# A change to a kernel

A Trainium2 kernel in Tile. Each change is traced through the code before it is run; then its result is given, and at the end why.

## The inputs

From the reference program:

~~~python
D_MODEL = 1024
BATCH = 1
SEQ = 256
DEPTH = 2
CHUNK = 64
N_META = 16
N_PAD = CHUNK - N_META
N_MIXERS = 2
RMS_EPS = 1e-6
L2_EPS = 1e-6
GDN_QK_HEADS = 8
GDN_V_HEADS = 16
GDN_HEAD_DIM = 128
GDN_CONV = 4
GDN_KEY_DIM = GDN_QK_HEADS * GDN_HEAD_DIM
GDN_VAL_DIM = GDN_V_HEADS * GDN_HEAD_DIM
GDN_QKV_DIM = 2 * GDN_KEY_DIM + GDN_VAL_DIM
GDN_IN = GDN_QKV_DIM + GDN_VAL_DIM + 2 * GDN_V_HEADS
ML_HEADS = 4
ML_QK_DIM = 128
ML_V_DIM = 256
ML_GATE_CAP = 15.0
ML_QK_TOT = ML_HEADS * ML_QK_DIM
ML_V_TOT = ML_HEADS * ML_V_DIM
ML_IN = 2 * ML_QK_TOT + 2 * ML_V_TOT + 2 * ML_HEADS
FFN_DIM = 2816
FFN_CONV = 3
N_GDN_LAYERS = (DEPTH + 1) // 2
N_ML_LAYERS = DEPTH // 2
DEPTH_2 = 1
MEM_LEN = 256
CHUNK_2 = 128
SG_GROUPS = 8
SG_GROUP_DIM = 64
SG_WIDTH = SG_GROUPS * SG_GROUP_DIM
MLA_HEADS = 8
MLA_NOPE = 64
MLA_ROPE = 32
MLA_V = 64
MLA_QK = MLA_NOPE + MLA_ROPE
MLA_Q_RANK = 384
MLA_KV_RANK = 256
MLA_WIDTH = MLA_HEADS * MLA_V
MEM_HEADS = 4
MEM_HEAD_DIM = 128
N_BRANCH = 3
def setup_inputs(seed=0):
    out = dict(first_inputs(seed))
    for name, value in second_inputs(seed + 1).items():
        if name != "x":
            out[name + "_2"] = value
    return out
def setup_inputs(seed=0):
    import zlib
    import numpy as np
    out = dict(_drawn_inputs(seed))
    spreads = {}
    factors = {'ffn_conv_b': 4.093,
     'ffn1_norm_2': 5.904,
     'mix_norm_2': 5.487,
     'b_gate_2': 8.0,
     'sg_ln_g_2': 22.352,
     'sg_ln_b_2': 47.763,
     'sg_b_2': 3.609,
     'mla_cq_norm_2': 8.0,
     'mla_ckv_norm_2': 8.0,
     'mla_q_norm_2': 8.0,
     'mla_k_norm_2': 8.0,
     'mem_norm_2': 8.0,
     'mem_q_norm_2': 8.0,
     'mem_k_norm_2': 8.0,
     'ffn2_norm_2': 6.057}
    for name, (base, spread) in spreads.items():
        noise = np.random.default_rng([zlib.crc32(name.encode()), seed]).standard_normal(out[name].shape)
        drawn = base * np.exp(spread * noise) if base else spread * noise
        out[name] = __import__('jax').numpy.asarray(drawn.astype(out[name].dtype))
    for name, factor in factors.items():
        out[name] = (out[name] * factor).astype(out[name].dtype)
    return out
~~~

## The kernel

This version passes the check below. Parts that the changes do not touch are left out, as marked.

~~~python
from contextlib import ExitStack
import numpy as np
import concourse.bass as bass
import concourse.tile as tile
from concourse import mybir
F32 = mybir.dt.float32
F32R = mybir.dt.float32r
BF16 = mybir.dt.bfloat16
F16 = mybir.dt.float16
I32 = mybir.dt.int32
AF = mybir.ActivationFunctionType
ALU = mybir.AluOpType
AX = mybir.AxisListType
PSUM = bass.MemoryType.PSUM
D = 1024
# ... lines 16 to 18 left out
KD = D // 128
# ... lines 20 to 49 left out
    same = i // 16 == j // 16
# ... lines 51 to 67 left out
SM_BUFS = {"y": 4, "rstd": 1, "rstd2": 1, "sg0": 1, "sg1": 1, "ma0": 1, "mb0": 1, "mc0": 1, "ssq": 1, "nwv": 1, "nwa": 1}
NW = (0, 1, 1)
# ... lines 70 to 73 left out
        self.on = False
        self.v = None
    def set(self, v=None):
        self.on, self.v = True, v
class Threads:
# ... lines 79 to 85 left out
        self.on = False
# ... lines 87 to 104 left out
    def note(self, key, outs, ins, n, ahead=False):
        a, b = self.COST[key]
        t = max([self.ready(x, key) for x in ins], default=0.0)
# ... lines 108 to 111 left out
        for x in ins:
# ... lines 113 to 115 left out
    def add(self, gens, first=True):
# ... lines 117 to 120 left out
        self.live = new + self.live if first else self.live + new
    def run(self, gens):
        self.on = True
        self.live = [[g, []] for g in gens]
# ... lines 125 to 144 left out
        self.on = False
# ... lines 146 to 168 left out
class Kern:
    def __init__(self, ctx, tc, ins, out):
# ... lines 171 to 180 left out
        self.i = ins
# ... lines 182 to 193 left out
        self.mid = None
# ... lines 195 to 228 left out
    def bank(self, tag, shape, name):
        t = self.pb.tile(list(shape), F32, tag=tag, name=name)
# ... lines 231 to 236 left out
    def tt(self, out, a, b, op, eng=None):
        (eng or self.V).tensor_tensor(out, a, b, op)
    def stt(self, out, a, s, b, op0, op1):
        return self.V.scalar_tensor_tensor(out, a, s, b, op0, op1)
# ... lines 241 to 245 left out
    def act(self, out, in_, func, **k):
        inst = self.A.activation(out, in_, func, **k)
        if self.ordered and func not in (AF.Copy, AF.Identity, AF.Square, AF.Abs):
            self.order(inst)
        return inst
    def split(self, h, l, src):
        self.A.copy(h, src)
        self.tt(l, src, h.bitcast(F32), ALU.subtract)
    def pv(self, c):
        return self.pvt[:, c:c + 1]
    def rsqrt_small(self, shape, src, n, eps, P=128, tag="rq_y"):
# ... lines 257 to 259 left out
        self.ts(v[:P], src, 1.0 / n, ALU.mult, eps, ALU.add)
        self.ts(y[:P].bitcast(I32), v[:P].bitcast(I32), -0.5, ALU.mult, 1597463007.0, ALU.add)
        for _ in range(3):
            self.stt(a[:P], y[:P], -0.5, y[:P], ALU.mult, ALU.mult)
            self.tt(a[:P], a[:P], v[:P], ALU.mult)
            self.stt(y[:P], a[:P], 1.5, y[:P], ALU.add, ALU.mult)
        return y
    def log1p_exp_neg_abs(self, shape, x):
        if self.lane == "u0":
            n = shape[1] * shape[2]
            t, s, q, p = (x[:, m * n:(m + 1) * n].rearrange("p (a b) -> p a b", a=shape[1]) for x in (
                self.ring("tl", "lp", (128, 256)) for _ in range(2)) for m in range(2))
        else:
            t, s, q, p = (self.tiny(shape, f"lp_{n}") for n in "tsqp")
        self.act(t[:], x, AF.Abs)
        self.act(t[:], t[:], AF.Exp, scale=-1.0)
        self.ts(s[:], t[:], 2.0, ALU.add)
        self.V.reciprocal(s[:], s[:])
        self.tt(s[:], s[:], t[:], ALU.mult)
        self.tt(q[:], s[:], s[:], ALU.mult)
        self.ts(p[:], q[:], 2.0 / 17, ALU.mult)
        for k in range(7, 0, -1):
            self.stt(p[:], p[:], 2.0 / (2 * k + 1), q[:], ALU.add, ALU.mult)
        self.stt(p[:], p[:], 2.0, s[:], ALU.add, ALU.mult)
        return p
    def wload(self, w, k0, nk, c0, nc_, pieces=1, late=None, own=None, eng=None):
        key = w.tensor.name, k0, c0
        if key in self.ready:
            return self.ready.pop(key)
        tile = own or (lambda name, dt: (self.p_raw if name == "wraw" else self.p_hl).tile(
            [128, nk, nc_], dt, tag=name, name=name))
        r = tile("wraw", F32)
        self.A.ahead = self.V.ahead = self.G.ahead = True
        h, l = tile("wh", F32R), tile("wl", F32R)
        self.SY.dma_start(
            r[:], w[k0 * 128:(k0 + nk) * 128, c0:c0 + nc_].rearrange("(k p) c -> p k c", p=128))
        self.nload = getattr(self, "nload", 0) + 1
        every = POOL_EVERY[self.seg]
        if eng is not None:
            pass
        elif not self.ordered or self.mixing or self.nload <= self.near_load or every and self.nload % every == 0:
            eng, pieces = self.nc.gpsimd if self.ordered or self.mixing else self.G, 2
        else:
            eng = self.V
        sub = [(slice(k, k + nk // pieces), slice(None)) for k in range(0, nk, nk // pieces)] if nk >= pieces else [
            (slice(None), slice(c, c + nc_ // pieces)) for c in range(0, nc_, nc_ // pieces)]
        inst = self.A.copy(h[:], r[:])
        def low():
            for a, b in sub:
                eng.tensor_tensor(l[:, a, b], r[:, a, b], h[:, a, b].bitcast(F32), ALU.subtract)
        if late is None:
            low()
        else:
            if self.ordered:
                self.order(inst)
            late.append(low)
        self.A.ahead = self.V.ahead = self.G.ahead = False
        return h, l
    def linear(self, *args):
        for _ in self.linear_g(*args):
            pass
    def linear_g(self, w, c0, ncols, K, X, N, fn, ps=None):
        nm = ncols // 128
        ps = ps or [self.ps((128, N)) for _ in range(nm)]
        step = 1024 // ncols
        for k0 in range(0, K, step):
            nk = min(step, K - k0)
            h, l = self.wload(w, k0, nk, c0, ncols)
            for m in range(nm):
                c = slice(m * 128, m * 128 + 128)
                for k in range(nk):
                    x = X[k0 + k]
                    if isinstance(x, Event):
                        yield x
                        x = x.v
                    xh, xl = x
                    last = k0 + k == K - 1
                    yield [xl]
                    self.mm(ps[m][:], h[:, k, c], xh, k0 + k == 0, False)
                    self.mm(ps[m][:], h[:, k, c], xl, False, False)
                    self.mm(ps[m][:], l[:, k, c], xh, False, last)
        for m in range(nm):
            fn(m, ps[m][:])
    def linears_g(self, jobs, K, X, N, ready=None):
# ... lines 344 to 353 stand in the diff
            both = list(enumerate(ps))
            for part in [both] if k0 + 4 < K else [both[:2], both[2:]]:
                for k in range(4):
                    xh, xl = X[k0 + k]
                    yield [xl]
                    for j in range(3):
                        for n, p in part:
                            w = hl[n // 2][j == 1]
                            c = slice(n % 2 * 128, n % 2 * 128 + 128)
                            self.mm(p[:], w[:, k, c], xl if j == 2 else xh, k0 + k == j == 0, k0 + k == K - 1 and j == 2)
        if ready:
            yield ready
        for n, p in enumerate(ps):
            jobs[n // 2][2](n % 2, p[:])
    def linear_t(self, w, c0, ncols, K, X, spans, outs):
        step = min(K, 1024 // ncols)
        for k0 in range(0, K, step):
            nk = min(step, K - k0)
            h, l = self.wload(w, k0, nk, c0, ncols)
            for (o, P), out in zip(spans, outs):
                for k in range(nk):
                    xh, xl = (x[:, o:o + P] for x in X[k0 + k])
                    last = k0 + k == K - 1
                    self.mm(out, xh, h[:, k, :], k0 + k == 0, False)
                    self.mm(out, xl, h[:, k, :], False, False)
                    self.mm(out, xh, l[:, k, :], False, last)
    def setup(self):
        nc, i = self.nc, self.i
        self.tc.keep_in_program_order(nc.scalar.preload_act_table_set("exp_and_others"))
        self.c = self.cst([128, NKEEP], name="cc")
        x = i["x"][0]
        self.xt = [[self.hslot((128, 512), F32, "xt") for _ in range(2)] for t in range(3)]
        hf = [slice(n * 512, n * 512 + 512) for n in range(2)]
        for n in range(2):
            self.A.dma_start(self.xt[2][n][0:16], x[240:256, hf[n]])
            self.SY.dma_start(self.xt[1][n][:], x[112:240, hf[n]])
        for n in range(2):
            self.A.dma_start(self.xt[0][n][0:16], i["meta_tokens"][:, hf[n]])
            self.SY.dma_start(self.xt[0][n][16:128], x[0:112, hf[n]])
        self.norms = self.row_load(self.SY, [(i["norm_w"].rearrange("l s (k p) -> (l s k) p", p=128), 64)])
        self.eye = self.cst([128, 128], name="eye")
        self.ident = self.eye[:]
        self.G.memset(self.eye[:], 0.0)
        self.G.affine_select(out=self.eye[:], in_=self.eye[:], compare_op=ALU.not_equal, fill=1.0, base=0,
                             pattern=[[-1, 128]], channel_multiplier=1)
        self.tri = self.c[:, CTRI:CTRI + 128]
        self.zero = self.cst([128, 512], BF16, name="zero")
        self.G.memset(self.zero[:], 0.0)
        self.ones = self.cst([128, 128], name="ones")
        self.G.memset(self.ones[:], 1.0)
        self.eps = self.cst([128, 1], name="epst")
        self.G.memset(self.eps[:], EPS)
        self.pvt = self.cst([128, NVEC], name="pvt")
        self.identb = self.cst([128, 128], BF16, name="identb")
        self.G.tensor_copy(self.identb[:], self.ident)
        self.identh = self.cst([128, 128], F16, name="identh")
        self.G.tensor_copy(self.identh[:], self.ident)
        self.SY.dma_start(self.c[:], i["consts"][:, 0:NKEEP])
        self.selr = self.cst([96, 48 + 4], F32R, name="selr")
        self.G.tensor_copy(self.selr[:], self.c[:96, CSEL:CSEL + 52])
        self.negb = self.cst([128, 4, 128], BF16, name="negb")
        self.low = self.cst([128, 1, 128], BF16, name="low")
        self.lvl = self.cst([128, 4, 2, 128], mybir.dt.uint8, name="lvl")
        self.al = self.cst([128, 16], name="al")
        self.db = self.cst([128, 16], name="db")
    def masks(self):
        i = self.i
        self.SY.dma_start(self.al[:], i["gdn_a_log"].to_broadcast([128, 16]))
        self.SY.dma_start(self.db[:], i["gdn_dt_bias"].to_broadcast([128, 16]))
        self.convs = self.row_load(self.SY, [(i["gdn_conv_w"][0].rearrange("j (c p) -> (j c) p", p=128), 128)])
        for c, dst in ((CNEG, self.negb[:]), (CLV, self.low[:]), (CLV + 128, self.lvl[:, :, 1]), (CLVT, self.lvl[:, :, 0])):
            n = dst.shape[1]
            t = self.vslot((128, n, 128), F32, "ctmp")
            self.SY.dma_start(t[:], i["consts"][:, c:c + n * 128].rearrange("p (a b) -> p a b", a=n))
            self.G.tensor_copy(dst, t[:])
    def row_load(self, q, parts, r=None):
        if r is None:
            r = self.p_s.tile([128, 128], F32, tag="vrow", name="vrow", bufs=2)
        o = 0
        for ap, m in parts:
# ... lines 434 to 471 left out
    def order(self, inst):
        self.tc.stamp_issue_order_token(getattr(inst, "ins", inst), "table")
# ... lines 474 to 488 left out
    def colsum(self, parts, N, tag="pc0"):
        p = self.bank(tag, (128, N), "rsp")
        for n, x in enumerate(parts):
            yield [x]
            self.mm(p[:], self.ones[:], x, n == 0, n == len(parts) - 1)
        return p
    def rstd(self, r, x, n, newton=True):
        v, a = (self.sm(r.shape[1], name=t, tag=t)[:] for t in ("nwv", "nwa"))
        self.act(r, x, AF.Ln, scale=1.0 / n, bias=self.eps[:, 0:1])
        self.act(r, r, AF.Exp, scale=-0.5)
        if newton:
            self.ts(v, x, -0.5 / n, ALU.mult, -0.5 * EPS, ALU.add)
        if not newton:
            return
        self.tt(a, r, r, ALU.mult)
        self.tt(a, a, v, ALU.mult)
        self.stt(r, a, 1.5, r, ALU.add, ALU.mult)
    def xslots(self, N=T):
        xs = []
        for k in range(KD):
            t = self.p_x.tile([128, 2, T], F32R, tag="x", name="xhl")
            xs.append((t[:, 0, :N], t[:, 1, :N]))
        return xs
    def accumulate(self, acc, m, sq):
        if m == 0:
            return
        if m < KD - 1:
            self.tt(acc[0], acc[0], sq, ALU.add)
        else:
            acc.append(sq)
    def square(self, acc, m, x, N, tag):
        if m == 0:
            t = self.sm(N, "acc", f"{tag}0")
            acc.append(t[:])
        else:
            t = self.sm(N, "sq", f"{tag}1")
        self.act(t[:], x, AF.Square)
        self.accumulate(acc, m, t[:])
    def normed(self, src, wcol, r, N, before=lambda k: None):
        X = self.xslots(N)
        for k in range(KD):
            before(k)
            y = self.sm(N, "xn", "y")
            self.stt(y[:], src[k], self.pv(wcol + k), r[:], ALU.mult, ALU.mult)
            self.split(X[k][0], X[k][1], y[:])
        return X
    def token_scale(self, acc, N, done):
        yield self.part_done
        p = yield from self.colsum_end(0, acc[1])
        r = self.r = self.sm(N, "rstd", "rstd")
        self.rstd(r[:], p[:], D, NW[2])
        yield [r[:], "pc0"]
        p = self.bank("pc0", (128, 2, 128), "rtp")
        for t in range(2):
            self.tr(p[:, t, :], r[:, t * 128:t * 128 + 128])
        rt = self.rt = self.cst([128, 2], name="rtok", tag="al")
        self.V.tensor_copy(rt[:], p[:, :, 0])
        done.set()
    def sumsq(self, go, then):
        yield go
        yield ["pc0"]
        p = self.bank("pc0", (128, T), "rsp")
        self.by_rows(p, self.ss[:, 0, :], self.p_b1.tile([128, 4, 128], F32, tag="msq", name="rd", bufs=2))
        c = self.ssq = self.sm(T, "ssq", "ssq")
        self.V.tensor_copy(c[:], p[:])
        yield from then()
    def ffn_loads(self, w):
        return [(w, 0, 4, 0, 256), (w, 0, 4, FF, 256), (w, 4, 4, 0, 256)]
    def mix_begin(self, src, N):
        self.mw = [self.cslot((128, 2, T), F32, "mw") for _ in range(4)]
        self.macc, self.mcross, self.mwacc = [], [], []
        self.msrc = src
    def mix_tile(self, m, ps, wcol, N):
        if m == 3:
            self.half.set()
        if m == 5:
            self.table("natural_log_exp_and_others")
        w = self.mw[m // 2][:, m % 2, :N]
        self.square(self.macc, m, ps, N, "ma")
        self.act(w, ps, AF.Copy, scale=self.pv(wcol + m))
        self.square(self.mwacc, m, w, N, "mb")
        t = self.sm(N, "cross", "mc0" if m == 0 else "mc1")
        self.tt(t[:], self.msrc[m], w, ALU.mult)
        if m == 0:
            self.mcross.append(t[:])
        else:
            self.accumulate(self.mcross, m, t[:])
        if m == KD - 2:
            self.th.add([self.early([self.macc], N)])
    def prefetch(self, loads, late=None, eng=None):
        for w, *a in loads:
            self.ready[w.tensor.name, a[0], a[2]] = self.wload(w, *a[:4], late=late, own=a[4] if a[4:] else None, eng=eng)
    def warm(self, n, x):
        p = self.bank("pb0", (128, T), "warm")
        for _ in range(n):
            yield [x]
            self.mm(p[:, :x.shape[1]], self.ones[:], x)
    def mix_end(self, src, wcol, N, loads=(), late=1, full=True):
        late = len(loads) - late
        self.prefetch(loads[:late])
# ... lines 589 to 596 stand in the diff
            t = (self.hslot if full else self.xslot)(dt=F32R, name="xr")
            raw.append((t[:, 0, :N], t[:, 1, :N]))
        if N == T:
            yield from self.warm(5, self.macc[0])
        c = self.ssq[:, T - N:]
        r2 = self.r = self.sm(N, "rstd2", "rstd2")
        u = self.sm(N, "sqn", "y")
        w = [self.mw[k // 2][:, k % 2:k % 2 + 1, :N] for k in range(2)] + [self.mw[n][:, :, :N] for n in (1, 2, 3)]
        s2 = [self.hst[:, k:k + n, T - N:] for k, n in ((0, 1), (1, 1), (2, 2), (4, 2), (6, 2))]
        def residual(n):
            self.tt(w[n], w[n], r[:, None, :].to_broadcast([128, w[n].shape[1], N]), ALU.mult)
# ... lines 608 to 614 stand in the diff
        with self.tc.manual_schedule(engines={mybir.EngineType.DVE, mybir.EngineType.Activation}):
            self.rstd(r[:], pm[:], D, NW[0])
            self.seg += 1
            self.near_load = 0
            residual(0)
            high(0)
            residual(1)
            high(1)
            low(0)
            residual(2)
            high(2, 3)
            low(1)
            wlow = []
            self.prefetch(loads[late:], wlow, self.V)
            residual(3)
            high(4, 5)
            low(2, 3)
            for f in wlow:
                f()
            residual(4)
# ... lines 635 to 646 stand in the diff
    def scaled_operand(self, src, wcol, N):
        X = []
        for k, (h, l) in enumerate(self.xslots(N)):
            y = self.sm(N, "xn", "y")
            self.stt(y[:], src[k], self.pv(wcol + k), self.r[:], ALU.mult, ALU.mult)
            self.split(h, l, y[:])
            X.append((h, l))
            yield X
    def scaled(self, p, N=S):
        y = self.sm(N, "py")
        self.tt(y[:], p, self.r[:], ALU.mult)
        return y[:]
    def embed(self):
        self.hst = self.cst([128, KD, T], name="hst")
        self.hs = [self.hst[:, k, :] for k in range(KD)]
        f = self.xt
        ss = self.cst([128, 2, 3], name="ss0")
        st = self.tiny([128, 2, 6], "ss1")
        mv = self.tiny([128, 2], "ss2")
        w = self.i["gdn_w_in"][0]
        X = self.xslots()
        def prefetch(*a):
            late = []
            self.ready[w.tensor.name, a[0], a[2]] = self.wload(w, *a, eng=self.V, late=late)
            return late
        with self.tc.manual_schedule(engines={mybir.EngineType.DVE}):
            self.V.memset(ss[:], 1.0)
            self.V.memset(ss[:, 1, 1:2], 0.0)
            for t in (2, 0):
                for n in range(2):
                    P = TT[t][1]
                    junk = self.vslot((128, 512), F32, "junk")
                    self.act(junk[:P], f[t][n][:P], AF.Square, accum_out=ss[:P, n, t:t + 1])
            for n in range(2):
                self.V.bn_stats(st[:, n, :], f[1][n][:])
            self.lane = "u1"
            p = self.plane("warm", (128, 512))
            for _ in range(35):
                self.mm(p[:], self.zero[:, :128], self.zero[:])
            self.lane = None
            self.V.bn_aggr(mv[:], st[:])
            self.stt(ss[:, 0, 1:2], mv[:, 0:1], mv[:, 0:1], mv[:, 1:2], ALU.mult, ALU.add)
            self.ts(ss[:, 0, 1:2], ss[:, 0, 1:2], float(D), ALU.mult)
            self.tt(ss[:, 0, :], ss[:, 0, :], ss[:, 1, :], ALU.add)
            self.ss = ss
            r = self.rsqrt_small([128, 3], ss[:, 0, :], D, EPS)
            rd = self.vslot((128, 3, 128), F32, "rd")
            for t, (o, P) in enumerate(TT):
                self.ts(rd[:P, t, :P], self.ident[:P, :P], r[:P, t:t + 1], ALU.mult)
            self.columns(self.norms, 0)
            low = {1: prefetch(0, KD, 6144, 32), 3: prefetch(0, 4, 1024, 256), 6: prefetch(4, 4, 1024, 256)}
            self.masks()
            for k in range(KD):
                self.lane = k % 4
                p = self.plane("xp", (128, T))
                for t, (o, P) in enumerate(TT):
                    self.mm(p[:, o:o + P], f[t][k // 4][:P, (k % 4) * 128:(k % 4) * 128 + 128], rd[:P, t, :P], t == 0, True)
                self.act(X[k][0], p[:], AF.Copy, scale=self.pv(k))
                self.stt(X[k][1], p[:], self.pv(k), X[k][0].bitcast(F32), ALU.mult, ALU.subtract)
                for fn in low.get(k, ()):
                    fn()
            self.lane = None
        self.th.add([self.residual()])
        return X
    def residual(self):
        for k in range(KD):
            yield [f"p{k % 4}", 10.0 + 1.0 * k]
            self.lane = k % 4
            p = self.plane("trx", (128, T))
            for t, (o, P) in enumerate(TT):
                self.tr(p[:, o:o + P], self.xt[t][k // 4][:P, (k % 4) * 128:(k % 4) * 128 + 128], P)
            self.A.copy(self.hs[k], p[:])
    def by_rows(self, p, r, d):
        for t, (o, P) in enumerate(TT):
            self.ts(d[:P, t, :P], self.ident[:P, :P], r[:P, t:t + 1], ALU.mult)
            self.mm(p[:, o:o + P], self.ones[:P], d[:P, t, :P], t == 0, True)
    def row_product(self, w, c0, ncols, X, p, own=None):
        h, l = self.wload(w, 0, KD, c0, ncols, own=own)
        for k, (xh, xl) in enumerate(X):
            yield [xl]
# ... lines 727 to 729 left out
    def gdn_gates(self, X):
# ... lines 731 to 752 left out
        self.stt(g[:], ax, 0.0, l[:, :, 16:32], ALU.max, ALU.add)
        self.stt(g[:], g[:], -1.0, al[:, None, :].to_broadcast([128, 3, 16]), ALU.mult, ALU.mult)
        self.stt(lb[:], bx, 0.0, l[:, :, 0:16], ALU.min, ALU.subtract)
# ... lines 756 to 785 left out
        for n, (src, sgn) in enumerate(((Pq, 1.0), (G, 1.0), (G, -1.0))):
            if n < 2:
                self.A.copy(hi[:], src[:])
                self.V.tensor_copy(st[:, :, n * 32:n * 32 + 16], hi[:].bitcast(F32))
                self.tt(st[:, :, n * 32 + 16:n * 32 + 32], src[:], hi[:].bitcast(F32), ALU.subtract)
# ... lines 791 to 803 left out
    def conv4(self, ps, ct, out):
        w = lambda j: self.pv(PV_GC + j * 32 + ct)
# ... lines 806 to 808 left out
        self.act(y[:], ps, AF.Copy, scale=w(3))
        for s in (1, 2, 3):
            self.stt(y[:, s:], x[:, :T - s], w(3 - s), y[:, s:], ALU.mult, ALU.add)
# ... lines 812 to 816 left out
        else:
            self.stt(out, th[:], 1.0, y[:], ALU.add, ALU.mult)
# ... lines 819 to 829 left out
    def unit_kq(self, x, c):
# ... lines 831 to 843 left out
        for h in range(n):
            self.act(kq[:, h, :], p[:, h, :], AF.Copy, scale=r[:, h:h + 1])
# ... lines 846 to 856 left out
    def wy_inverse(self, B, n, top):
# ... lines 858 to 876 left out
        while 2 * s <= top:
# ... lines 878 to 883 left out
            self.act(Y[:], yp[:], AF.Copy, scale=-1.0)
# ... lines 885 to 906 left out
        self.stt(Z[:], z[:], -1.0, idb, ALU.mult, ALU.add)
        yield [Z[:], Rm, f"p{lane}"]
        self.lane = lane
        r2 = self.plane("r2p")
        for h in range(n):
            self.mm(r2[:, h, :], Z[:, h, :], Rm[:, h, :], True, True)
        R2 = self.lslot("t", "R2")
        self.tt(R2[:], r2[:], Rm, ALU.add)
# ... lines 915 to 932 left out
    def gdn_pre(self, q, c, kqT, v):
# ... lines 934 to 951 left out
        for h in range(2):
            self.act(bv[:, h, :], vp[:, h, :], AF.Copy, scale=self.beta[:, c, h0 + h:h0 + h + 1])
        return BA, bv
    def gdn_core(self, q, c, kq, kqT, BA, bv, ss, state_of):
# ... lines 956 to 960 left out
        if c:
# ... lines 962 to 969 left out
            for h in range(2):
                self.stt(vi[:, h, :], ks[:, 0, h, :], self.cbg[:, h0 + h:h0 + h + 1], bv[:, h, :], ALU.mult, ALU.add)
            for h in range(2):
                self.act(on[:, h, :], ks[:, 1, h, :], AF.Copy, scale=self.eg[:, h0 + h:h0 + h + 1])
# ... lines 974 to 986 left out
        def state():
# ... lines 988 to 991 left out
            if c:
                for h in range(2):
                    self.stt(S_[:, h, :], S_[:, h, :], self.gt[:, h0 + h:h0 + h + 1], sp[:, h, :], ALU.mult, ALU.add)
# ... lines 995 to 1021 left out
    def gdn_tail_pre(self):
# ... lines 1023 to 1061 left out
        for e in range(2):
            self.act(bv[:, e, :], vp[:, e, :], AF.Copy, scale=cb[:, e, 1:2])
# ... lines 1064 to 1111 left out
    def gdn(self, X):
# ... lines 1113 to 1124 left out
        on, zs, ot, Y = {}, [], [], []
# ... lines 1126 to 1196 left out
        def split(n, c):
            h, l = Y[n]
            self.act(h[:, :, c], zs[n][:, :, c], AF.Copy, scale=gw[:, 0:1])
            self.stt(l[:, :, c], zs[n][:, :, c], gw[:, 0:1], h[:, :, c].bitcast(F32), ALU.mult, ALU.subtract)
        def gating():
            for n in range(8):
# ... lines 1203 to 1205 left out
                if n == 0:
                    self.ts(gw[:], self.pv(PV_GDN), 0.5, ALU.mult)
# ... lines 1208 to 1214 left out
        self.th.add([lane(n) for n in range(4)] + [first_chunks(), second_chunks(), gating()])
# ... lines 1216 to 1224 left out
    def gdn_z(self, X, n):
        z = (self.hslot if n < 6 else self.vslot)(name="zs")
        def gate(m, p):
            th = self.sm(name="zth", tag="th")
            self.act(th[:], p, AF.Tanh, scale=0.5)
            self.stt(z[:, m, :], th[:], 1.0, p, ALU.add, ALU.mult)
        yield from self.linear_g(self.i["gdn_w_in"][0], 4096 + n * 256, 256, KD, X, T, gate)
        return z
    def project_out(self, w, Y, nk, N, tile_fn, then=None):
# ... lines 1234 to 1243 left out
    def conv_ffn(self, X, l, N, lead):
        raw, todo = X
# ... lines 1246 to 1249 left out
        def conv(p, ct):
            y = self.sm(NO, "fy")
            w = lambda j: self.pv(base + j * 44 + ct)
            self.act(y[:], p[:, lead:], AF.Identity, scale=w(2), bias=w(3))
            for s in (1, 2):
                if lead:
                    self.stt(y[:], p[:, lead - s:N - s], w(2 - s), y[:], ALU.mult, ALU.add)
                else:
                    self.stt(y[:, s:], p[:, :N - s], w(2 - s), y[:, s:], ALU.mult, ALU.add)
            return y
        Y = []
        for c in range(KF // 2):
# ... lines 1262 to 1273 left out
            x = raw if c < 3 else X
# ... lines 1275 to 1277 left out
            else:
                for c0, fn in ((c * 256, gate), (FF + c * 256, up)):
                    ps = [self.bank(b, (128, N), "ps") for b in ("pc0", "pc1")] if c == 1 and fn is gate else None
# ... lines 1281 to 1292 left out
    def ml_gates(self, X, done):
# ... lines 1294 to 1322 left out
        self.stt(lf[:], ga[:, :, 4:8], 0.0, l[:], ALU.min, ALU.subtract)
# ... lines 1324 to 1354 left out
    def ml_head(self, h, q, k, v, og, nw, N, Y, done):
        bank = ("pc0", "pc1", "pc2", "pb0")[h]
# ... lines 1357 to 1428 left out
        for a, b, ts in ((0, 256, (0, 1)), (256, T, (2,))):
# ... lines 1430 to 1436 left out
            self.stt(y[:, :, lo:b], og[:, :, lo:b], 1.0, p[:, :, lo - a:], ALU.add, ALU.mult)
        for m in range(2):
            c = nw[:, 2 * h + m:2 * h + m + 1]
            u, uh, ul = (x[:, m, T - N:] for x in (y, hh, hl))
            self.act(uh, u, AF.Copy, scale=c)
            self.stt(ul, u, c, uh.bitcast(F32), ALU.mult, ALU.subtract)
            Y[2 * h + m].set((uh, ul))
        done.set()
    def mlstm(self, X, N):
        raw, todo = X
# ... lines 1447 to 1452 left out
        at = lambda kind, n, m=None: (ev.setdefault((kind, n), Event()),
                                      lambda: tl[kind, n] if m is None else tl[kind, n][:, m, :])
        done = self.ml_heads = [Event() for _ in range(4)]
        self.th.add([self.ml_gates(raw, self.ml_done)] + [
            self.ml_head(h, at("q", h // 2, h % 2), at("k", h // 2, h % 2), at("v", h), at("o", h), nw, N, Y, done[h])
            for h in range(4)])
        def job(kind, n):
# ... lines 1460 to 1462 left out
            def take(m, p):
                if kind == "o":
                    self.act(t[:, m, T - N:], p, AF.Tanh, scale=0.5)
                elif (kind, n) in raws:
                    self.stt(t[:, m, :], p, sc, self.r[:], ALU.mult, ALU.mult)
                else:
                    self.act(t[:, m, :], p, AF.Copy, scale=sc)
# ... lines 1470 to 1473 left out
        yield from self.linears_g([job("q", 0), job("k", 0)], KD, raw, T)
        X = next(todo) and next(todo)
        for kind, n in (("v", 0), ("v", 1), ("q", 1), ("k", 1), ("v", 2), ("v", 3), ("o", 0), ("o", 1), ("o", 2), ("o", 3)):
# ... lines 1477 to 1479 left out
            else:
                yield from self.linear_g(w, c0, 256, KD, raw if (kind, n) in raws else X, T, fn)
# ... lines 1482 to 1486 left out
    def first(self):
# ... lines 1488 to 1494 left out
        self.pb = self.pool(self.ctx, "pb", 1, space=PSUM)
# ... lines 1496 to 1520 left out
        N = S + 2
# ... lines 1522 to 1565 left out
    def swiglu_up(self, X, w, extra=None, late=False, ready=None):
        Y = []
        for c in range(KF // 2):
# ... lines 1569 to 1581 left out
            else:
                ps = [self.bank(b, (128, S), "ps") for b in ("pc0", "pc1")] if c == 1 else None
# ... lines 1584 to 1588 left out
    def add_begin(self, wcol):
        self.macc, self.nextX, self.nextw = [], self.xslots(S), wcol
    def add_tile(self, m, ps, scale):
# ... lines 1592 to 1594 left out
        if scale == 0.5:
            y = self.sm(S, "ady", "y")
            self.stt(y[:], ps, scale, self.r[:], ALU.mult, ALU.mult)
            self.tt(x, x, y[:], ALU.add)
        else:
            self.stt(x, ps, scale, x, ALU.mult, ALU.add)
        h, l = self.nextX[m]
        w = self.pv(self.nextw + m)
        self.act(h, x, AF.Copy, scale=w)
        self.stt(l, x, w, h.bitcast(F32), ALU.mult, ALU.subtract)
# ... lines 1605 to 1612 left out
    def mem_prep(self):
# ... lines 1614 to 1623 left out
        r = self.rsqrt_small([128, 2], ss[:, 0, :], D, EPS)
# ... lines 1625 to 1627 left out
    def mem_rows(self):
# ... lines 1629 to 1631 left out
        for k in range(KD):
            tag = f"pb{k % 2}"
# ... lines 1634 to 1639 left out
            w = self.pv(PV_MEM + k)
            self.act(x[:, 0, :], p[:], AF.Copy, scale=w)
            self.stt(x[:, 1, :], p[:], w, x[:, 0, :].bitcast(F32), ALU.mult, ALU.subtract)
# ... lines 1643 to 1645 left out
            r = self.p_raw.tile([128, 2, 512], F32, tag="wraw", name="wraw")
# ... lines 1647 to 1655 left out
    def mem_product(self, *js):
        for j in js:
            h, l = self.mwt.pop(j)
            if j % 4 == 0:
                yield ["pb0", "pb1"]
                self.mps = [self.bank(f"pb{t}", (128, 512), "memp") for t in range(2)]
# ... lines 1662 to 1684 left out
    def mem_keys(self):
# ... lines 1686 to 1696 left out
        for t in range(2):
# ... lines 1698 to 1701 left out
            for n in range(2):
                self.act(kT[n][:, :, t * 128:t * 128 + 128], p[:, 2 * n:2 * n + 2, :], AF.Copy, scale=self.pv(PV_MK))
    def rope_tables(self):
# ... lines 1705 to 1721 left out
        for c in (c1, c2, c3):
            self.stt(a[:], n[:], -c, a[:], ALU.mult, ALU.add)
# ... lines 1724 to 1745 left out
    def b2(self, tag, shape, name, bufs=1, dt=F32):
        return self.p_b2.tile(list(shape), dt, tag=tag, name=name, bufs=bufs)
    def latent(self, lat, wcol):
        acc = self.sm(S, "lacc", "ma0" if wcol == PV_CQ else "mb0")
        lat["acc"], lat["Y"] = acc, []
        def take(p):
            x = self.hslot((128, 2, S), F32R, "lat")
            n = len(lat["Y"])
            g = self.pv(wcol + n)
            self.act(x[:, 0, :], p, AF.Copy, scale=g)
            self.stt(x[:, 1, :], p, g, x[:, 0, :].bitcast(F32), ALU.mult, ALU.subtract)
# ... lines 1757 to 1889 left out
    def mem_lane(self, qm, Y, start, done):
# ... lines 1891 to 1893 left out
        bank = "pc2"
        for t in range(2):
# ... lines 1896 to 1908 left out
            self.act(q[:], p[:], AF.Copy, scale=self.pv(PV_MQ))
# ... lines 1910 to 1918 left out
    def spatial(self, vs, us, Y, done):
        i = self.i
        ws = []
        for n, w in enumerate(self.sgw):
            yield [w[:], "pc2"]
            p = self.bank("pc2", (128, 4, 128), "sgwp")
# ... lines 1925 to 1930 left out
        for t in range(2):
# ... lines 1932 to 1935 left out
            yield [v[:], us[0][1][:], us[1][1][:], "pc2"]
            p = self.bank("pc2", (128, 4, 128), "sgy")
# ... lines 1938 to 1950 left out
    def mixers(self, X):
# ... lines 1952 to 1993 left out
        yield from self.linear_g(W, 1280, 128, KD, X, S, lambda m, p: take_q(p), [self.bank("pc0", (128, S), "ps")])
# ... lines 1995 to 2018 left out
        def queries(t, p):
            x = qm[t][1] = self.vslot((128, 512), F32, "qmt")
            self.act(x[:], p[:], AF.Copy, scale=self.rt[:, t:t + 1])
            qm[t][0].set()
        def gate(b, c, out):
            def take(m, p):
                self.act(out[m], self.scaled(p), AF.Tanh, scale=0.5, bias=self.pv(PV_BG + (b * 4 + c) * 2 + m))
# ... lines 2026 to 2031 left out
        for g in range(2):
            q = [self.b2(f"qt{t}", (128, 4, 96), "qtok") for t in range(2)]
            k = [self.b2(f"kt{t}", (128, 4, 96), "ktok") for t in range(2)]
            def take_uq(t, p):
                self.act(q[t][:], p[:].rearrange("p (a b) -> p a b", a=4), AF.Copy, scale=rq[:, t:t + 1])
            def take_ukv(t, p):
                pr = p[:].rearrange("p (a b) -> p a b", a=4)
                self.act(k[t][:, :, 0:64], pr[:, :, 0:64], AF.Copy, scale=rk[:, t:t + 1])
                self.V.tensor_copy(k[t][:, :, 64:96], self.kr[:, t:t + 1, :].to_broadcast([128, 4, 32]))
                self.act(vt[t][:, 4 * g:4 * g + 4, :], pr[:, :, 64:128], AF.Copy, scale=rk[:, t:t + 1])
# ... lines 2042 to 2053 left out
        self.th.add([self.mla_lane(t, qT, kT, vt, branch_b, sg_done, rope_done, mla_done[t]) for t in range(2)] +
                    [self.mem_lane(qm, yc, sg_done, mem_done)])
# ... lines 2056 to 2058 left out
        def merge(b, c, th, last=False):
            def take(m, p):
                g = mg[c][:, m, :]
                if b == 0:
                    self.stt(g, th[m], 1.0, p, ALU.add, ALU.mult)
                    return
                y = self.sm(S, "bgy")
                self.stt(y[:], th[m], 1.0, p, ALU.add, ALU.mult)
                self.tt(g, g, y[:], ALU.add)
                if last:
# ... lines 2069 to 2071 left out
                    self.act(h, g, AF.Copy, scale=0.5)
                    self.stt(l, g, 0.5, h.bitcast(F32), ALU.mult, ALU.subtract)
# ... lines 2074 to 2101 left out
    def last(self):
# ... lines 2103 to 2107 left out
        def take(t, p):
            x = xt[2 * t + n]
            self.stt(x[:], p[:], rh[:, t:t + 1], x[:], ALU.mult, ALU.add)
# ... lines 2111 to 2113 left out
def build(tc, ins, out):
    with ExitStack() as ctx:
        k = Kern(ctx, tc, ins, out)
        k.setup()
        with tc.manual_schedule(engines={mybir.EngineType.PE}):
# ... lines 2119 to 2124 left out
def kernel(**inputs):
# ... lines 2126 to 2133 left out
    out = nc.dram_tensor("out_0_dram", (S, D), F32, kind="ExternalOutput").ap()
# ... lines 2135 to 2137 left out
    return r.results[0]["out_0_dram"].reshape(1, S, D)
~~~

## The check

Each version is built for the chip and then run in the instruction-level simulator with its race detector on. The run must end, and the outputs must be finite and agree with the reference within bounds. A version can fail by a data race, a semaphore race, a deadlock, NaN or inf, wrong values, a read of memory that it has not written, or a refusal by the build. The simulator fills memory that was never written with NaN and refuses most reads of bytes that still belong to an earlier tile. Tile gives a tile its slot at its first write; tiles of one tag take their slots in the order in which the code first writes them, while other ready work may be reordered; a deadlock over slots is found when the kernel is built.

## Change 1, to the kernel above

~~~diff
--- before.py
+++ after.py
@@ -344,10 +344,10 @@
         ps = [self.ps((128, N)) for _ in range(3)] + [self.bank("pc2", (128, N), "ps")]
         for k0 in range(0, K, 4):
             if k0 and self.mid:
-                with self.tc.issue_after(self.last_low.ins):
+                with self.tc.issue_after(self.last_low.ins), self.tc.manual_schedule(
+                        engines={mybir.EngineType.DVE, mybir.EngineType.Activation}):
                     hl = [self.wload(w, k0, 4, c0, 256, eng=self.V) for w, c0, fn in jobs]
-                    with self.tc.issue_after(self.last_high.ins):
-                        self.mid()
+                    self.mid()
                 self.mid = None
             else:
                 hl = [self.wload(w, k0, 4, c0, 256) for w, c0, fn in jobs]
@@ -589,8 +589,8 @@
         yield self.part_done
         pm = yield from self.colsum_end(0, self.macc[1])
         pb = yield from self.colsum(self.mwacc, N, "pc1")
-        yield ["pc2"]
-        pa = yield from self.colsum(self.mcross, N, "pc2")
+        yield ["pc0"]
+        pa = yield from self.colsum(self.mcross, N, "pc0")
         r = self.sm(N, "rstd", "rstd")
         raw = []
         for k in range(KD):
@@ -608,7 +608,7 @@
             self.tt(s2[n], s2[n], w[n], ALU.add)
         def high(*ks):
             for k in ks:
-                self.last_high = self.act(raw[k][0], src[k], AF.Copy, scale=self.pv(wcol + k))
+                self.act(raw[k][0], src[k], AF.Copy, scale=self.pv(wcol + k))
         def low(*ks):
             for k in ks:
                 self.last_low = self.stt(raw[k][1], src[k], self.pv(wcol + k), raw[k][0].bitcast(F32), ALU.mult, ALU.subtract)
@@ -635,12 +635,11 @@
             high(6, 7)
             low(4, 5, 6, 7)
         def token_scale():
-            with self.tc.manual_schedule(engines={mybir.EngineType.DVE, mybir.EngineType.Activation}):
-                self.tt(u[:], pb[:], r[:], ALU.mult)
-                self.stt(u[:], pa[:], 2.0, u[:], ALU.mult, ALU.add)
-                self.tt(u[:], u[:], r[:], ALU.mult)
-                self.tt(c, u[:], c, ALU.add)
-                self.rstd(r2[:], c, D, NW[1])
+            self.tt(u[:], pb[:], r[:], ALU.mult)
+            self.stt(u[:], pa[:], 2.0, u[:], ALU.mult, ALU.add)
+            self.tt(u[:], u[:], r[:], ALU.mult)
+            self.tt(c, u[:], c, ALU.add)
+            self.rstd(r2[:], c, D, NW[1])
             self.near_load = self.nload + POOL_FIRST[self.seg]
         self.mid = token_scale
         return raw, self.scaled_operand(src, wcol, N) if full else None
~~~

### Trace

1. The diff, hunk by hunk.
 - `linears_g`: the weight loads for `k0 = 4` and `self.mid()` now share one `manual_schedule` over DVE and Activation, inside `issue_after(self.last_low.ins)`. The inner `issue_after(self.last_high.ins)` is gone.
 - `mix_end`: `pa`, the column sum of `mcross`, moves from bank tag `pc2` to `pc0`, and the yielded readiness key moves with it.
 - `high`: it no longer stores `self.last_high`.
 - `token_scale`: the same five statements, without their own `manual_schedule`.
 No shape, index, dtype or semaphore is named. No tile is added.

2. Names first. `self.last_high` was read in one printed place, the removed `with` line. `self.last_low` is still set by `low`, whose final call `low(4, 5, 6, 7)` leaves the instruction for k = 7. `stt` returns the instruction, so `.ins` exists as before. Left-out lines could use `last_high`, but no printed line does. `self.mid = token_scale` is still set, and its printed caller is the one inside the new `manual_schedule`.

3. `pa` in `pc0`. Which tiles share that tag? `pm` comes from `self.colsum_end(0, self.macc[1])`, whose lines are left out; `colsum` defaults to `pc0`, so `pm` is taken to live there. The pool is `self.pool(self.ctx, "pb", 1, space=PSUM)`, one slot per tag. So `pa`, first written by `self.mm(p[:], self.ones[:], x, n == 0, ...)`, must wait for the release of `pm`, whose reader is traced later: `self.rstd(r[:], pm[:], D, NW[0])`. Would the matmul overwrite `pm` before that read? A tile's release depends on all its accessors, so the slot passes on only after the read. A stale or clobbered `pm` does not arise.

4. Can that wait close on itself? PE runs in program order (`manual_schedule(engines={mybir.EngineType.PE})` around the build). The order is: `pm` matmuls, `pb` matmuls in `pc1`, `pa` matmuls, five `warm` matmuls in `pb0` if `N == T`, then the linear. `pa` waits for every reader of `pm`. With `NW = (0, 1, 1)`, `NW[0]` is 0, so `rstd` runs the Ln on `pm`, then an Exp on `r`, and returns; the Newton `ts` on `x` is skipped. The single reader is the Ln on Activation. It needs `pm`, `self.eps` and a slot for `r`, none of which comes from `pa` or `warm`. It is also first in the DVE/Activation block of `mix_end`, ahead of `residual(0)`.

5. One more edge into the Ln: `act` calls `self.order(inst)` for table functions when `self.ordered`. Could a table activation of another thread be traced between the `pa` matmuls and the Ln, and depend on a PE instruction after `pa`? That would be a cycle. The yields in `colsum` and `warm` do let other generators run. `mix_tile` switches at m = 5 to `natural_log_exp_and_others`. The printed companion is `self.early([self.macc], N)`, whose name points at the square sum. The bodies of the threads that might be live are left out, so this remains a risk that no printed line turns into a cycle.

6. Accumulation bits. The PSUM page of the Trainium skill says that a first matmul clears the whole bank for the quadrants it writes, which would ruin another open group there. `pm` and `pa` occupy `pc0` one after the other, `pm` being complete and read before `pa` begins with its start flag at n = 0. Within `pa`, the last part closes the group. No second group is open in that bank.

7. Now the new order on DVE and Activation. For K = 8 the loop has k0 = 0 and k0 = 4. At 0, `hl` is loaded or taken from `ready`. At 4, loads not already prefetched issue `A.copy(h)` and a DVE subtraction, and only afterwards come the `token_scale` operations. So `mid` now sits behind weight loads whose `wh`/`wl` slots may need the k0 = 0 matmuls to finish. Do those matmuls need `mid`?

8. In the old layout they did: `ps` includes `self.bank("pc2", (128, N), "ps")`, first written at k0 = 0, while `pa` stayed in `pc2` until `mid` read it. With the new order that layout could have closed: fourth accumulator waits for `mid`, `mid` for the loads, the loads for slots held by those matmuls. Here `pa` is in `pc0`. The fourth accumulator in `pc2` no longer has `pa` as predecessor, and the other three come from `self.ps`, whose lines are left out. The k0 = 0 matmuls need `xh`, `xl` from `high` and `low`, all before the `issue_after` point. The chain runs: lows, k0 = 0 matmuls, slot, loads, `mid`. It has no return edge.

9. Who next takes `pc0` or `pc1` while `mid` is pending? In `conv_ffn`, the banks `("pc0", "pc1")` are taken at c = 1, after the first pair of products. In `mlstm`, head 0 uses `pc0`, but it waits on q, k, v and o events set by later evacuations. `ml_gates` is added before `linears_g` and its bank lines are left out. A gate product in `pc0` traced before `mid` would put a wait on `pa`'s reader ahead of the k0 = 0 matmuls. That could close a cycle if weight slots were also short, and the printed lines show neither condition.

10. Data order of `mid`. Its first operation reads `pb` and `r`, the second reads `pa`, then `c` is updated and `rstd(r2, c, D, NW[1])` does Ln, Exp and the Newton step. Every pair is a tracked tile dependency, so losing the nested `manual_schedule` loses no wait. The skill warns that a same-engine read after write needs a semaphore on VectorE; Tile makes those from tile accesses, and `manual_schedule` is not a critical section.

11. Losing the `last_high` edge. The Ln in `mid` reads `c`, which follows DVE work issued after `last_low`; that one reads `raw[7][0]` from the last `high`. So the Ln still follows the highs, through data and the issue order behind `last_low`. The load's `A.copy` was outside that edge before too. It writes a fresh `wh` tile and reads `wraw`; a slot is granted only after release, so an early position cannot overwrite a weight in use.

12. Operand legality. `self.stt(u[:], pa[:], 2.0, u[:], ...)` still has one PSUM tensor input, as does `tt(u, pb, r)`. The bank size is unchanged. Arithmetic and rounding are identical.

13. Weighing. The riskiest new access is `pa`'s first write in `pc0` behind `pm`; it is closed by `NW[0] = 0` and the Ln on `pm` leading the block with no dependency on later PE work. The second is `mid` behind the loads, closed by `pa` having left `pc2`. What remains is a slot or issue-order deadlock through unseen threads on `pc0` or the table token. It is possible but not shown, so a pass is forecast.

Verdict before the run: it passes the check (chance of passing: 69 in 100).

### Result

The version passed the check. It also gave the right result on a Trainium2 chip.

## Why change 1 passed

A near version deadlocked:

~~~text
DeadlockException: Deadlock detected!
Tile ps_6052 (needed by I-6056, InstMatmult from kernel.py::153) is waiting for a slot of tag 'pc2' of pool 'pb' (bufs=1); all of that tag's slots are held by rsp_5988.
Tile wh_6104 (needed by I-6107, InstTensorCopy from kernel.py::153) is waiting for a slot of tag 'wh' (without tag= or offset=, a tile's tag is its name) of pool 'phl' (bufs=3); all of that tag's slots are held by wh_5971, wh_5977, wh_6027.
Tile wraw_6312 (needed by I-6315, InstDMACopy from kernel.py::294) is waiting for a slot of tag 'wraw' (without tag= or offset=, a tile's tag is its name) of pool 'praw' (bufs=3); all of that tag's slots are held by wraw_6103, wraw_6224, wraw_6255.
[cut]
~~~

From that version to this one:

~~~diff
--- before.py
+++ after.py
@@ -590,6 +590,6 @@
         pm = yield from self.colsum_end(0, self.macc[1])
         pb = yield from self.colsum(self.mwacc, N, "pc1")
-        yield ["pc2"]
-        pa = yield from self.colsum(self.mcross, N, "pc2")
+        yield ["pc0"]
+        pa = yield from self.colsum(self.mcross, N, "pc0")
         r = self.sm(N, "rstd", "rstd")
         raw = []
~~~

The change puts `self.mid()` behind the weight loads for `k0 = 4`, inside one `manual_schedule` over DVE and Activation. `mid` is the printed reader of `pa`, so `pa` keeps its bank until those loads have issued. The loads need `wh` slots, and those are given back only when earlier matmuls finish. The line that keeps this open is `pa = yield from self.colsum(self.mcross, N, "pc0")`. The fourth accumulator of `linears_g`, `self.bank("pc2", (128, N), "ps")`, then need not wait for `pa`.

The near version differs only in keeping `pa` in `pc2`. Its message shows two waits of the cycle: `ps_6052` waits for `pc2`, held by `rsp_5988` (likely `pa`, since `colsum` names its tile "rsp"); `wh_6104` waits for tag `wh`, whose 3 slots are held by `wh_5971`, `wh_5977` and `wh_6027`, likely operands of the blocked matmuls. The copy into `wh_6104`, numbered after the blocked matmul, fits a `k0 = 4` load, which precedes `mid`, and `mid` would free `pc2`.

In `pc0`, `pa` follows `pm`, likely in that bank. With `NW[0]` = 0, `rstd` reads `pm` once, in the Ln at the head of the scheduled block of `mix_end`, before that block's own loads and those for `k0 = 4`.

The trace in hindsight. Step 8 decided it: it derived the cycle of accumulator, `mid`, loads and weight slots for `pa` in `pc2`, and the message of the near version shows the `pc2` and `wh` waits. Step 4 closed the new wait on `pm` through `NW[0]` = 0.

Steps 3 and 4 take `pm` to be in `pc0` although `colsum_end` is left out. Steps 5 and 9 left doubts about the table order, other users of `pc0` and threads not printed; the finished build settles those for deadlock. Step 8 also left the banks of `self.ps` unseen. The chip's right result adds that the moved bank and the new order gave correct values there.

To carry over. When a PSUM tile's last reader is moved behind weight loads in a fixed engine order, check whether matmuls that must free those loads' slots first need that tile's bank; if they do, the slots deadlock.
